# A decoder layer mixing attention and short convolution, with gated feed-forward

A Trainium2 kernel in raw Bass, and a series of changes to it. Each change is traced through the code, then its result is given.

The kernel carries 512 prompt columns and 8 sample columns together (T = 520) through one layer. The sync queue streams weight units into `wraw`, the Scalar engine makes the high part `whi`, the Vector engine the remainder `wlo`, and the Tensor engine multiplies high and low parts into PSUM. Each of the 8 head pairs takes 12 weight units, and the attention of pair `a`, in steps `g`, is interleaved with the units of the next pair; the attention of the last pair runs beside the first output projection. The Pool queue loads cached keys, cached values, biases and residual tiles and sums squares. Every engine runs its own program, and only counting semaphores such as `s_prob`, `s_qb` and `s_key` order one engine against another.

## The inputs

The reference program's inputs, by name, type and shape:

~~~text
x_prompt: float32 [1, 512, 2048]
x_sample: float32 [8, 1, 2048]
p_prompt: float32 [1, 1, 512, 256]
p_sample: float32 [1, 8, 1, 256]
cache_k: float32 [1, 8, 256, 16, 64]
cache_v: float32 [1, 8, 256, 16, 64]
state_conv: float32 [1, 8, 2, 1024]
rel_bias: float32 [32, 16]
g_mix: float32 [1, 2048]
w_in: float32 [1, 2048, 6144]
q_norm: float32 [1, 64]
k_norm: float32 [1, 64]
conv_w: float32 [1, 3, 1024]
g_attn_out: float32 [1, 1024]
g_conv_out: float32 [1, 1024]
w_out: float32 [1, 2048, 2048]
g_ffn: float32 [1, 2048]
w_gate: float32 [1, 2048, 5632]
w_up: float32 [1, 2048, 5632]
w_down: float32 [1, 5632, 2048]
g_ple: float32 [1, 2048]
w_ple_gate: float32 [1, 2048, 2048]
w_ple_proj: float32 [1, 256, 2048]
~~~

## The kernel

This version passes the check below. Parts that the changes do not touch are left out, as marked.

~~~python
from contextlib import ExitStack
import numpy as np
import concourse.bass as bass
from concourse import mybir
F32 = mybir.dt.float32
F32R = mybir.dt.float32r
ALU = mybir.AluOpType
ACT = mybir.ActivationFunctionType
X = mybir.AxisListType.X
P = 128
D_MODEL, SEQ, DEC, PAST = 2048, 512, 8, 256
HEADS, HD = 16, 64
D_ATTN = HEADS * HD
D_CONV = D_MODEL - D_ATTN
D_FF, D_PLE = 5632, 256
BUCKETS, MAX_EXACT, MAX_DIST = 32, 16, 2048
DIL_STEPS, DILATIONS = 128, (1, 4, 16)
EPS = 1e-6
MASKED = -1e30
T = SEQ + DEC
HALF = T // 2
KT = D_MODEL // P
KA = D_ATTN // P
KC = D_CONV // P
QB = SEQ // P
KU = 8
UNIT = KU * P
RAW, HILO = 2, 4
CHUNK = 11
CHUNKS = D_FF // P // CHUNK
DOWN = (6, 5)
KCACHE = PAST // P
KP = D_PLE // P
BIAS_W = 640
ROW_W = PAST + 1
V_, K_, Q_, H_, C_, B_ = 2 * D_ATTN, D_ATTN, 0, 3 * D_ATTN, 3 * D_ATTN + 2 * D_CONV, 3 * D_ATTN + D_CONV
KINDS = (V_, K_, Q_, H_, C_, B_)
PAIR_UNITS = 2 * len(KINDS)
U_CONV = KA * PAIR_UNITS
U_ATTN = U_CONV + KT
U_FFN = U_ATTN + KT
CHUNK_UNITS = 4 * CHUNK + 2 * KT
U_PLE = U_FFN + CHUNKS * CHUNK_UNITS
PT = 4
U_GATE = U_PLE + KT // PT
T_CONV = KA * len(KINDS)
T_ATTN = T_CONV + KT
T_FFN = T_ATTN + KT
CHUNK_TILES = 2 * CHUNK + KT
T_PLE = T_FFN + CHUNKS * CHUNK_TILES
T_GATE = T_PLE + KT
ROWS = dict(mix=0, ffn=KT, ple=2 * KT, attn=3 * KT, conv=3 * KT + KA, taps=3 * KT + KA + KC)
ROWS["q"] = ROWS["taps"] + 3 * KC
ROWS["k"] = ROWS["q"] + 1
N_ROWS = ROWS["k"] + 1
SQ_X = KT
SQ_CONV = SQ_X + 2 * (KC + KA - 1)
SQ_ATTN = SQ_X + 2 * (KC + KA)
SQ_FFN = SQ_ATTN + 2 * KT
SQ_PLE = SQ_FFN + 2 * KT
N_X, N_CONV, N_ATTN, N_FFN, N_PLE = range(1, 6)
CONSTANTS = 13
PIECES = 8
XP = KT // PIECES
START_SPLITS = (2, 5, 9, 12)
# ... lines 66 to 81 left out
    def __init__(self, first, per=0, turn=0):
        assert first % HILO == 0 and per % HILO == 0
        self.first, self.per, self.turn = first, per, turn
    def count(self, u):
        return self.turn * self.per + (self.first + u + 1)
    def landed(self, u):
        return self.turn * (16 * self.per // RAW) + 16 * ((self.first + u) // RAW + 1)
def build(nc, x_prompt, x_sample, p_prompt, p_sample, cache_k, cache_v, state_conv, rel_bias, g_mix,
# ... lines 90 to 94 left out
    xt_dram = nc.dram_tensor("xt_dram", (P, KT, T), F32, kind="Internal").ap()
    bias_dram = nc.dram_tensor("bias_dram", (HEADS, BIAS_W), F32, kind="Internal").ap()
    skew_dram = nc.dram_tensor("skew_dram", (HEADS, P, SEQ), F32, kind="Internal").ap()
    row_dram = nc.dram_tensor("row_dram", (KA, DEC, 2, ROW_W), F32, kind="Internal").ap()
    ctx = ExitStack()
    def sem(name):
        return ctx.enter_context(nc.semaphore(name))
    def sb(name, shape, dt=F32, scope=None):
        return (scope or ctx).enter_context(nc.sbuf_tensor(name, shape, dt))
# ... lines 104 to 112 left out
    rstd = sb("rstd", [P, T])
    gsq = sb("gsq", [P, T])
    tmp = sb("tmp", [P, 4, T])
    headsum = sb("headsum", [P, P])
    half_mask = sb("half_mask", [P, 2])
    state_t = sb("state_t", [P, KC, 2 * DEC])
    row = tmp[0:2 * DEC, 3, 0:ROW_W]
    conv, gate_t, sq, qk_rstd = (tmp[:, n, :] for n in range(4))
    res, act_t, acc_h = tmp[:, 0:2, :], tmp[:, 2, :], tmp[:, 3, :]
    mixers = ExitStack()
    sums = sb("sums", [P, 2, T], scope=mixers)
    acc_conv, acc_attn = sums[:, 0, :], sums[:, 1, :]
    rstd_attn = acc_conv
# ... lines 126 to 137 left out
    small_nat = sb("small_nat", [DEC + 2, 3, P], scope=mix)
    u_t = sb("u_t", [P, 2 + T], scope=mix)
    skew = sb("skew", [P, 2, SEQ], scope=mix)
    prob = sb("prob", [P, 2, SEQ], scope=mix)
    pthi = sb("pthi", [P, QB, 2, P], F32R, mix)
    ptlo = sb("ptlo", [P, QB, 2, P], F32R, mix)
    stats = sb("stats", [P, 3], scope=mix)
    kv = sb("kv", [P, DEC * KCACHE, P], scope=mix)
    qkv_s = sb("qkv_s", [P, 3, DEC], scope=mix)
    kq_s = sb("kq_s", [P, DEC], scope=mix)
    kq_pair = sb("kq_pair", [P, DEC, 2], scope=mix)
    key_sc = sb("key_sc", [P, KCACHE, 2 * DEC], scope=mix)
    row_bias = sb("row_bias", [2 * DEC, ROW_W], scope=mix)
    row_stats = sb("row_stats", [2 * DEC, 3], scope=mix)
    new_diag = sb("new_diag", [2 * DEC, 2 * DEC], scope=mix)
    p_cols = sb("p_cols", [P, 3, 2 * DEC], scope=mix)
    out_s = sb("out_s", [P, DEC, 2], scope=mix)
    mix.close()
    start = ExitStack()
    x_nat = sb("x_nat", [P, QB, D_MODEL], scope=start)
# ... lines 158 to 182 left out
    acc = ctx.enter_context(nc.psum_tensor("acc", [P, 2, 2, 512], F32))
    aux = ctx.enter_context(nc.psum_tensor("aux", [P, 4, 512], F32))
    BANK_S, BANK_D, BANK_T, BANK_O = range(4)
    def halves(tile):
        return tile.rearrange("p (h t) -> p h t", h=2)
    def acc_of(slot):
        return acc[:, slot, :, 0:HALF]
# ... lines 190 to 208 left out
    s_nat, s_natsb, s_vhi, s_v2 = sem("nat_transposed"), sem("nat_copied"), sem("v_hi"), sem("v_split")
    s_u, s_tap, s_conv = sem("u_ready"), sem("conv_tap"), sem("conv_ready")
    s_ident, s_sqs, s_zero, s_pad = (sem("identity_cleared"), sem("squares_step"), sem("squares_cleared"),
                                     sem("u_padded"))
    d_v, d_k, d_small = sem("v_stored"), sem("k_stored"), sem("small_stored")
    l_skew = sem("skew_landed")
    s_score, s_biased, s_nmax, s_exp = sem("scores"), sem("biased"), sem("row_max_negated"), sem("exponentials")
    s_rden, s_prob, s_pt, s_pthi, s_pt2, s_pv, s_o = (sem("row_sum_inverted"), sem("probabilities"),
                                                      sem("probs_transposed"), sem("probs_hi"), sem("probs_split"),
                                                      sem("values_weighted"), sem("attention_read"))
    l_kc, l_vc, l_row = sem("cached_k_landed"), sem("cached_v_landed"), sem("row_bias_landed")
    s_qb, s_mul, s_key, s_str, s_row, s_sexp, s_pc, s_spv, s_out = (
        sem("q_spread"), sem("keys_times_q"), sem("key_scores"), sem("samples_transposed"),
        sem("row_step"), sem("row_exponentials"), sem("prob_columns"), sem("cached_values_weighted"),
        sem("sample_step"))
    s_nsum, s_nroot, s_ninv = sem("norm_summed"), sem("norm_root"), sem("norm_rstd")
    l_res = [sem(f"residual_landed{i}") for i in range(2)]
    s_h = sem("h_tile_summed")
    s_sig, s_f, s_fhi, s_f2 = sem("sigmoid"), sem("hidden_step"), sem("hidden_hi"), sem("hidden_split")
# ... lines 228 to 232 left out
    FIRST = Span(0)
# ... lines 234 to 236 left out
        def load(at, u, w, k0, nk, col, width=P):
            if not (at.first + u < RAW):
                sp.wait_ge(s_wlo, at.count(u) - RAW)
                sp.sem_inc(s_freed, 1)
            sp.dma_start(wraw[:, u % RAW, 0:nk * width].rearrange("p (k m) -> p k m", k=nk),
                         w[k0 * P:(k0 + nk) * P, bass.ds(col, width)].rearrange("(k p) m -> p k m", p=P)
                         ).then_inc(landed[u % RAW], 16)
        def pair(at, j):
            for n, kind in enumerate(KINDS):
                load(at, 2 * n, w_in, 0, KU, j * P + kind)
                load(at, 2 * n + 1, w_in, KU, KU, j * P + kind)
# ... lines 248 to 261 left out
        def chunk_of(first, row0, col0):
            with sp.Fori(0, CHUNK) as f:
                at = Span(first, 4, f)
                for n, w in enumerate((w_gate, w_up)):
                    load(at, 2 * n, w, 0, KU, f * P + col0)
                    load(at, 2 * n + 1, w, KU, KU, f * P + col0)
            with sp.Fori(0, KT // 2) as i:
                at = Span(first + 4 * CHUNK, 4, i)
                for b in range(2):
                    load(at, b, w_down, row0, DOWN[0], i * (2 * P) + b * P)
                for b in range(2):
                    load(at, 2 + b, w_down, row0 + DOWN[0], DOWN[1], i * (2 * P) + b * P)
# ... lines 274 to 283 left out
    def _(pe):
# ... lines 285 to 302 left out
        def spread_sum(lhs, tile):
            for h in range(2):
                done = mm(aux[:, BANK_S + h, 0:HALF], lhs[:, :], tile[:, h * HALF:(h + 1) * HALF], start=True, stop=True)
            return done
        def products(out, hi, lo, rhi, rlo, begin, end):
            mm(out, hi, rhi, start=begin, stop=False)
            mm(out, hi, rlo, start=False, stop=False)
            return mm(out, lo, rhi, start=False, stop=end)
        def attention(a, g):
# ... lines 312 to 325 left out
            if 1 <= g <= 8:
# ... lines 327 to 329 left out
                else:
                    pe.wait_ge(s_pt2, 8 * a + c)
                pe.wait_ge(s_prob, 8 * a + (c + 1))
                for kb in range(c % QB + 1):
                    done = nc.tensor.transpose(aux[:, BANK_T, kb * P:(kb + 1) * P],
                                               prob[:, c % 2, kb * P:(kb + 1) * P], ident[:, :])
                done.then_inc(s_pt, 1)
            if g <= 7:
# ... lines 338 to 341 left out
                else:
                    pe.wait_ge(s_biased, 8 * a + g)
                rows = slice(e * HD, (e + 1) * HD)
                done = products(aux[:, BANK_S, 0:(qb + 1) * P],
                                qhi[rows, qb * P:(qb + 1) * P], qlo[rows, qb * P:(qb + 1) * P],
                                khi[rows, 0:(qb + 1) * P], klo[rows, 0:(qb + 1) * P], True, True)
                done.then_inc(s_score, 1)
            if g in (1, 2):
                if g == 1:
                    pe.wait_ge(s_cols, 3 * a + 3)
                if g == 2:
                    pe.wait_ge(s_mul, 2 * a + 1)
                for b in range(4):
                    n = 4 * (g - 1) + b
                    done = nc.tensor.transpose(aux[:, BANK_D, b * P:(b + 1) * P],
                                               qkv_s[:, 0, n:n + 1].broadcast_to([P, P]), ident[:, :])
                done.then_inc(s_qb, 1)
            if g == 5:
                pe.wait_ge(s_key, 4 * a + 4)
                for t in range(KCACHE):
                    nc.tensor.transpose(aux[0:2 * DEC, BANK_D, t * P:(t + 1) * P], key_sc[:, t, :], ident[:, :])
                mm(aux[0:2 * DEC, BANK_D, PAST:PAST + 1], kq_pair[:, :, :], ones[:, 0:1],
                   start=True, stop=True).then_inc(s_str, 1)
            if g == 7:
                pe.wait_ge(s_row, 5 * a + 5)
                mm(aux[:, BANK_D, KCACHE * 2 * DEC:(KCACHE + 1) * 2 * DEC], ones[0:2 * DEC, :], new_diag[:, :],
                   start=True, stop=True)
                for t in range(KCACHE):
                    done = nc.tensor.transpose(aux[:, BANK_D, t * 2 * DEC:(t + 1) * 2 * DEC],
                                               row[:, t * P:(t + 1) * P], ident[0:2 * DEC, 0:2 * DEC])
                done.then_inc(s_str, 1)
            if g == 8:
                pe.wait_ge(s_pc, a + 1)
                pe.wait_ge(l_vc, 16 * a + 16)
                for b in range(DEC):
                    for t in range(KCACHE):
                        done = mm(aux[:, BANK_D, 2 * b:2 * b + 2], kv[:, KCACHE * b + t, :],
                                  p_cols[:, t, 2 * b:2 * b + 2], start=t == 0, stop=t == KCACHE - 1)
                done.then_inc(s_spv, 1)
        def heads(j, a, g):
            if g == 9:
                if a is not None:
                    pe.wait_ge(s_biased, 8 * a + 8)
                    pe.wait_ge(s_out, 4 * a + 4)
                pe.wait_ge(s_sq, 2 * j + 1)
                spread_sum(headsum, sq).then_inc(s_ssq, 1)
# ... lines 388 to 427 left out
        def transpose_x(t):
            if t % XP == 0:
                pe.wait_ge(l_x[t // XP], 16)
            if t >= 4:
                pe.wait_ge(s_xt, t - 3)
            for b in range(QB):
                done = nc.tensor.transpose(aux[:, t % 4, b * P:(b + 1) * P], x_nat[:, b, t * P:(t + 1) * P], ident[:, :])
            done.then_inc(s_tr0, 1)
        def transpose_later(n):
            transpose_x(KU + n)
# ... lines 438 to 486 left out
        def transpose_p():
            pe.wait_ge(l_p, 32)
            for t in range(KP):
                for q in range(QB):
                    nc.tensor.transpose(aux[:, BANK_T + t, q * P:(q + 1) * P], p_nat[:, q, t * P:(t + 1) * P],
                                        ident[:, :])
            for t in range(KP):
                done = nc.tensor.transpose(aux[:, BANK_S, t * DEC:(t + 1) * DEC],
                                           ps_nat[:, t * P:(t + 1) * P], ident[0:DEC, 0:DEC])
            done.then_inc(s_ptr, 1)
        def f_tile(at, c, f, fresh=False):
            for n in range(2):
                pe.wait_ge(s_read, f * 2 + (T_FFN + c * CHUNK_TILES + n - 1))
                for part in range(2):
                    unit(at, 2 * n + part, xhi, xlo, range(part * KU, (part + 1) * KU), n, part == 0, part == 1,
                         (s_x, 2 * KT + 1 + part * KU) if fresh and n == 0 else None)
                    if fresh and n == 0 and part == 0:
                        transpose_p()
                    if fresh and n == 1 and part == 0:
                        pe.wait_ge(s_p2, KP)
                        pe.wait_ge(s_sqs, SQ_FFN)
                        spread_sum(ones, acc_h).then_inc(s_nsum, 1)
# ... lines 509 to 544 left out
        def transpose_y(n):
            pe.wait_ge(s_y, n * 2)
            nc.tensor.transpose(aux[0:DEC, BANK_D, 0:P], y_t[:, SEQ:T], ident[:, :])
            for b in range(QB):
                done = nc.tensor.transpose(aux[:, BANK_S, b * P:(b + 1) * P], y_t[:, b * P:(b + 1) * P], ident[:, :])
            done.then_inc(s_ytr, 1)
# ... lines 551 to 569 left out
    def _(act):
        on = nc.scalar.activation
        def split(at, u):
            act.wait_ge(landed[u % RAW], at.landed(u))
            if not (at.first + u < HILO):
                act.wait_ge(s_unit, at.count(u) - HILO)
            on(whi[:, u % HILO, :], wraw[:, u % RAW, :], ACT.Copy).then_inc(s_whi, 1)
        def root_of(tile, width):
            return on(halves(tile[:, :]), aux_sum, ACT.Sqrt, bias=EPS, scale=1.0 / width)
        def attention(a, g):
            if 1 <= g <= 8:
                c = g - 1
                w = (c % QB + 1) * P
                act.wait_ge(s_pt, 8 * a + (c + 1))
                if c >= 2:
                    act.wait_ge(s_pv, 4 * a + c // 2)
                on(pthi[:, 0:c % QB + 1, c % 2, :], aux[:, BANK_T, 0:w].rearrange("p (k f) -> p k f", f=P), ACT.Copy
                   ).then_inc(s_pthi, 1)
            if g <= 7:
                w = (g % QB + 1) * P
                act.wait_ge(s_nmax, 8 * a + (g + 1))
                on(prob[:, g % 2, 0:w], prob[:, g % 2, 0:w], ACT.Exp, bias=stats[:, 0:1],
                   accum_out=stats[:, 1:2]).then_inc(s_exp, 1)
            if g == 5:
                act.wait_ge(s_row, 5 * a + 2)
                on(row[:, :], row[:, :], ACT.Exp, bias=row_stats[:, 0:1], accum_out=row_stats[:, 1:2]
                   ).then_inc(s_sexp, 1)
        def q_hi(j):
            act.wait_ge(s_qk, 2 * j + 2)
            on(qhi[:, :], q_t[:, 0:SEQ], ACT.Copy).then_inc(s_qkhi, 1)
        def heads(j, a, g, last):
            if g == 7:
                if a is not None:
# ... lines 603 to 605 left out
            if g == 9:
# ... lines 607 to 613 left out
                if a is not None:
                    act.wait_ge(s_score, 8 * a + 8)
                on(khi[:, :], k_t[:, 0:SEQ], ACT.Copy).then_inc(s_qkhi, 1)
            if g == 10:
# ... lines 618 to 620 left out
                if a is not None:
                    act.wait_ge(d_v, 16 * j)
                    act.wait_ge(d_small, 64 * j)
                on(v_nat[:, :, :], aux[:, BANK_T, :].rearrange("p (b f) -> p b f", b=QB), ACT.Copy).then_inc(s_natsb, 1)
                on(small_nat[0:DEC, 0, :], aux[0:DEC, BANK_O, 0:P], ACT.Copy).then_inc(s_natsb, 1)
                if a is not None:
# ... lines 627 to 631 left out
            if g == 11:
                act.wait_ge(s_nat, 2 * j + 2)
                if a is not None:
                    act.wait_ge(d_k, 16 * j)
                on(k_nat[:, :, :], aux[:, BANK_T, :].rearrange("p (b f) -> p b f", b=QB), ACT.Copy).then_inc(s_natsb, 1)
                on(small_nat[0:DEC, 1, :], aux[0:DEC, BANK_O, P:2 * P], ACT.Copy).then_inc(s_natsb, 1)
                on(small_nat[0:DEC + 2, 2, :], aux[0:DEC + 2, BANK_O, 2 * P:3 * P], ACT.Copy).then_inc(s_natsb, 1)
        def pair(at, j, a, last=False):
            for g in range(PAIR_UNITS):
                split(at, g + HILO)
                if a is None and g == 4:
                    act.wait_ge(s_nsum, N_X)
                    root_of(rstd, D_MODEL).then_inc(s_nroot, 1)
                if a is not None:
                    attention(a, g)
                heads(j, a, g, last)
                if last and g == 10:
                    act.wait_ge(s_unit, U_CONV - 1)
                    for c in range(KC - 1):
                        act.wait_ge(s_conv, c + 1)
                        conv_hi(c)
        def conv_hi(c):
            operand_hi(c, hid[:, KA + c, :], ROWS["conv"] + c).then_inc(s_xhi, 1)
        def operand_hi(m, source, gain):
            return on(xhi[:, m, :], source, ACT.Copy, scale=cols[:, bass.ds(gain, 1)])
        act.dma_start(mix_rows[:, :], g_mix[0].rearrange("(t p) -> t p", p=P)).then_inc(l_mix, 16)
        act.dma_start(xs_nat[:, :], x_sample[:, 0, :]).then_inc(l_xs, 16)
        for g in range(1, PIECES):
            at_g = slice(g * XP * P, (g + 1) * XP * P)
            act.dma_start(x_nat[:, :, at_g], x_prompt[0, :, at_g].rearrange("(b p) f -> p b f", p=P)
                          ).then_inc(l_x[g], 16)
        act.wait_ge(s_tr0, 1)
        on(cols[:, 0:KT], acc[:, 1, 1, 0:KT], ACT.Copy).then_inc(s_cp0, 1)
        act.wait_ge(s_tr0, 2)
        on(hid[:, :, SEQ:T], acc[:, 1, 0, 0:KT * DEC].rearrange("p (t b) -> p t b", b=DEC), ACT.Copy).then_inc(s_cp0, 1)
        def square_x(t):
            if t >= 4:
                act.wait_ge(s_sqs, t - 3)
            act.wait_ge(s_xt, t + 1)
            on(tmp[:, t % 4, :], hid[:, t, :], ACT.Square).then_inc(s_xsq, 1)
        for t in range(KT):
            act.wait_ge(s_tr0, t + 3)
# ... lines 674 to 682 left out
        on(cols[:, KT:N_ROWS], acc[:, 1, 1, 384:384 + N_ROWS - KT], ACT.Copy).then_inc(s_cp0, 1)
        on(state_t[:, :, :], acc[:, 1, 0, 384:512].rearrange("p (t b) -> p t b", t=KC), ACT.Copy).then_inc(s_cp0, 1)
        on(bias_sb.rearrange("h (a w) -> h a w", a=2), acc[0:HEADS, 1, :, 0:BIAS_W // 2], ACT.Copy).then_inc(s_cp0, 1)
        pair(FIRST, 0, None)
        with act.Fori(0, KA - 2) as a:
            pair(Span(PAIR_UNITS, PAIR_UNITS, a), a + 1, a)
        pair(Span((KA - 1) * PAIR_UNITS), KA - 1, KA - 2, last=True)
        at = Span(U_CONV)
        act.wait_ge(s_conv, KC)
        conv_hi(KC - 1)
        q_hi(KA - 1)
        for i in range(KT):
            split(at, i + HILO)
            if i == 0:
                act.wait_ge(s_nsum, N_CONV)
                on(rstd[:, 0:HALF], aux[:, BANK_D, 0:HALF], ACT.Sqrt, bias=EPS, scale=1.0 / D_CONV)
                on(rstd[:, HALF:T], aux[:, BANK_O, 0:HALF], ACT.Sqrt, bias=EPS, scale=1.0 / D_CONV).then_inc(s_nroot, 1)
            if 1 <= i <= PAIR_UNITS:
                attention(KA - 1, i - 1)
            if i < KA - 1:
                operand_hi(KC + i, hid[:, i, :], ROWS["attn"] + i).then_inc(s_xhi, 1)
            if i == 11:
                act.wait_ge(s_o, 2 * KA)
                act.wait_ge(s_out, 4 * KA)
                operand_hi(KT - 1, hid[:, KA - 1, :], ROWS["attn"] + KA - 1).then_inc(s_xhi, 1)
            if i == 14:
                act.wait_ge(s_nsum, N_ATTN)
# ... lines 710 to 763 left out
        def copy_y(n, slot):
            act.wait_ge(s_ytr, n)
            on(y_nat[:, slot, :, :], aux[:, BANK_S, :].rearrange("p (b f) -> p b f", b=QB), ACT.Copy).then_inc(s_ycp, 1)
            on(ys_nat[:, slot, :], aux[0:DEC, BANK_D, 0:P], ACT.Copy).then_inc(s_ycp, 1)
# ... lines 768 to 793 left out
    def _(dve):
        V = nc.vector
        def split(at, u):
            dve.wait_ge(s_whi, at.count(u))
            V.tensor_tensor(wlo[:, u % HILO, :], wraw[:, u % RAW, :], whi[:, u % HILO, :].bitcast(F32),
                            ALU.subtract).then_inc(s_wlo, 1)
        def scaled(out, slot, by):
            return V.tensor_tensor(halves(out), acc_of(slot), halves(by[:, :]), ALU.mult)
        def operand_lo(m, source, gain):
            return V.scalar_tensor_tensor(xlo[:, m, :], source, cols[:, bass.ds(gain, 1)],
                                          xhi[:, m, :].bitcast(F32), ALU.mult, ALU.subtract)
        def attention(a, g):
            if 1 <= g <= 8:
                c = g - 1
                w = (c % QB + 1) * P
                dve.wait_ge(s_pthi, 8 * a + (c + 1))
                V.tensor_tensor(ptlo[:, 0:c % QB + 1, c % 2, :], aux[:, BANK_T, 0:w].rearrange("p (k f) -> p k f", f=P),
                                pthi[:, 0:c % QB + 1, c % 2, :].bitcast(F32), ALU.subtract).then_inc(s_pt2, 1)
            if g == 5 or g == 9:
                e = (g - 5) // 4
                dve.wait_ge(s_pv, 4 * a + 2 * (e + 1))
                V.tensor_copy(hid[e * HD:(e + 1) * HD, a, 0:SEQ], aux[e * HD:(e + 1) * HD, BANK_O, :]).then_inc(s_o, 1)
            if g <= 7:
# ... lines 817 to 820 left out
                if g >= 2:
                    dve.wait_ge(s_pt, 8 * a + (g - 1))
                dve.wait_ge(s_score, 8 * a + (g + 1))
                V.scalar_tensor_tensor(buf, aux[:, BANK_S, 0:w], HD ** -0.5, skew[:, e, SEQ - w:SEQ],
                                       ALU.mult, ALU.add).then_inc(s_biased, 1)
                dve.wait_ge(s_biased, 8 * a + (g + 1))
                V.tensor_reduce(stats[:, 0:1], buf, X, ALU.max, negate=True).then_inc(s_nmax, 1)
            if g <= 7:
                buf = prob[:, g % 2, 0:(g % QB + 1) * P]
                dve.wait_ge(s_exp, 8 * a + (g + 1))
                V.reciprocal(stats[:, 2:3], stats[:, 1:2]).then_inc(s_rden, 1)
                dve.wait_ge(s_rden, 8 * a + (g + 1))
                V.tensor_scalar(buf, buf, stats[:, 2:3], None, ALU.mult).then_inc(s_prob, 1)
            if g == 1:
                dve.wait_ge(s_qb, 2 * a + 1)
                dve.wait_ge(l_kc, 16 * a + 16)
                keys_times_q(0).then_inc(s_mul, 1)
            if g == 2:
                dve.wait_ge(s_qb, 2 * a + 2)
                keys_times_q(1).then_inc(s_mul, 1)
            if g == 3:
                dve.wait_ge(s_mul, 2 * a + 2)
                for t in range(KCACHE):
                    V.tensor_reduce(key_sc[:, t, :].rearrange("p (b e) -> p b e", b=DEC),
                                    kv.rearrange("p (b t) (e d) -> p b t e d", t=KCACHE, e=2)[:, :, t, :, :],
                                    X, ALU.add).then_inc(s_key, 1)
                V.tensor_tensor(kq_s[:, :], qkv_s[:, 0, :], qkv_s[:, 1, :], ALU.mult).then_inc(s_key, 1)
                dve.wait_ge(s_key, 4 * a + 3)
                V.tensor_tensor(kq_pair[:, :, :], kq_s[:, :].unsqueeze(2).broadcast_to([P, DEC, 2]),
                                half_mask[:, :].unsqueeze(1).broadcast_to([P, DEC, 2]), ALU.mult).then_inc(s_key, 1)
            if g == 5:
                dve.wait_ge(l_row, 16 * a + 16)
                dve.wait_ge(s_str, 2 * a + 1)
                V.scalar_tensor_tensor(row[:, :], aux[0:2 * DEC, BANK_D, 0:ROW_W], HD ** -0.5, row_bias[:, :],
                                       ALU.mult, ALU.add).then_inc(s_row, 1)
                dve.wait_ge(s_row, 5 * a + 1)
                V.tensor_reduce(row_stats[:, 0:1], row[:, :], X, ALU.max, negate=True).then_inc(s_row, 1)
            if g == 6:
                dve.wait_ge(s_sexp, a + 1)
                V.reciprocal(row_stats[:, 2:3], row_stats[:, 1:2]).then_inc(s_row, 1)
                dve.wait_ge(s_row, 5 * a + 3)
                V.tensor_scalar(row[:, :], row[:, :], row_stats[:, 2:3], None, ALU.mult).then_inc(s_row, 1)
                dve.wait_ge(s_row, 5 * a + 4)
                V.tensor_scalar(new_diag[:, :], ident[0:2 * DEC, 0:2 * DEC], row[:, PAST:PAST + 1], None,
                                ALU.mult).then_inc(s_row, 1)
            if g == 7:
                dve.wait_ge(s_str, 2 * a + 2)
                V.tensor_copy(p_cols.rearrange("p t c -> p (t c)"), aux[:, BANK_D, 0:3 * 2 * DEC]).then_inc(s_pc, 1)
            if g == 8:
                dve.wait_ge(s_pc, a + 1)
                V.tensor_tensor(out_s[:, :, :], qkv_s[:, 2, :].unsqueeze(2).broadcast_to([P, DEC, 2]),
                                p_cols[:, KCACHE, :].rearrange("p (b e) -> p b e", b=DEC), ALU.mult).then_inc(s_out, 1)
                dve.wait_ge(s_out, 4 * a + 1)
                dve.wait_ge(s_spv, a + 1)
                V.tensor_tensor(out_s[:, :, :], out_s[:, :, :],
                                aux[:, BANK_D, 0:2 * DEC].rearrange("p (b e) -> p b e", b=DEC), ALU.add).then_inc(s_out, 1)
                dve.wait_ge(s_out, 4 * a + 2)
                for e in range(2):
                    V.tensor_copy(hid[e * HD:(e + 1) * HD, a, SEQ:T], out_s[e * HD:(e + 1) * HD, :, e]).then_inc(s_out, 1)
        def keys_times_q(e):
            part = kv.rearrange("p (b t) f -> p b t f", t=KCACHE)[:, 4 * e:4 * e + 4, :, :]
            return V.tensor_tensor(part, part, aux[:, BANK_D, :].rearrange("p (b f) -> p b f", b=4)
                                   .unsqueeze(2).broadcast_to([P, 4, KCACHE, P]), ALU.mult)
        def norm_q(j):
            norm_head(q_t, ROWS["q"], 2 * j + 1)
            V.tensor_copy(qkv_s[:, 0, :], q_t[:, SEQ:T]).then_inc(s_cols, 1)
            V.tensor_copy(qkv_s[:, 2, :], v_t[:, SEQ:T]).then_inc(s_cols, 1)
            dve.wait_ge(s_vhi, j + 1)
            V.tensor_tensor(vlo[:, :, :], v_nat[:, :, :], vhi[:, :, :].bitcast(F32), ALU.subtract).then_inc(s_v2, 1)
            dve.wait_ge(s_qkhi, 2 * j + 2)
            V.tensor_tensor(qlo[:, :], q_t[:, 0:SEQ], qhi[:, :].bitcast(F32), ALU.subtract).then_inc(s_qk2, 1)
        def heads(j, a, g, last):
            if a is None and g == 5:
                dve.wait_ge(d_bias, 16)
                V.memset(u_t[:, 0:2], 0.0).then_inc(s_pad, 1)
                dve.wait_ge(s_nroot, N_X)
                V.reciprocal(rstd[:, :], rstd[:, :]).then_inc(s_ninv, 1)
                dve.wait_ge(s_ninv, N_X)
                dve.wait_ge(s_read, 2)
                for tile in (v_t, k_t):
                    V.tensor_tensor(tile[:, :], tile[:, :], rstd[:, :], ALU.mult).then_inc(s_vk, 1)
            if g == 1:
                dve.wait_ge(s_unit, 12 * j + 2)
                if a is None:
                    V.tensor_copy(halves(v_t[:, :]), acc_of(0)).then_inc(s_read, 1)
# ... lines 906 to 933 left out
            if g == 10:
                def tap(t):
                    return cols[:, bass.ds(j + (ROWS["taps"] + t * KC), 1)]
# ... lines 937 to 941 left out
                for n, t in enumerate((1, 0)):
# ... lines 943 to 945 left out
                    V.scalar_tensor_tensor(conv[:, SEQ:T], old[:, :, t], tap(t), conv[:, SEQ:T],
                                           ALU.mult, ALU.add).then_inc(s_tap, 1)
                if not last:
                    norm_q(j)
            if g == 11:
                dve.wait_ge(s_unit, 12 * j + 12)
                scaled(gate_t[:, :], 1, rstd).then_inc(s_read, 1)
                dve.wait_ge(s_read, 6 * j + 6)
                dve.wait_ge(s_tap, 5 * j + 5)
                if a is None:
                    dve.wait_ge(d_spill, 64)
                V.tensor_tensor(hid[:, j + KA, :], conv[:, :], gate_t[:, :], ALU.mult).then_inc(s_conv, 1)
        def norm_head(tile, gain, n):
            dve.wait_ge(s_root, n + 1)
            V.reciprocal(qk_rstd[:, :], qk_rstd[:, :]).then_inc(s_inv, 1)
            dve.wait_ge(s_inv, n + 1)
            V.scalar_tensor_tensor(tile[:, :], tile[:, :], cols[:, gain:gain + 1], qk_rstd[:, :],
                                   ALU.mult, ALU.mult).then_inc(s_qk, 1)
            dve.wait_ge(s_qk, n + 1)
        def pair(at, j, a, last=False):
            for g in range(PAIR_UNITS):
                split(at, g + HILO)
                if a is not None:
                    attention(a, g)
                heads(j, a, g, last)
                if last and g == 10:
                    for c in range(KC - 1):
                        conv_lo(c)
        def conv_lo(c):
            dve.wait_ge(s_xhi, KT + c + 1)
            operand_lo(c, hid[:, KA + c, :], ROWS["conv"] + c).then_inc(s_x, 1)
        V.memset(ones[:, :], 1.0).then_inc(s_const, 1)
        V.memset(rel[BUCKETS:BUCKETS + 1, :], 1.0).then_inc(s_const, 1)
        V.memset(acc_conv, 0.0).then_inc(s_const, 1)
        V.memset(acc_attn, 0.0).then_inc(s_const, 1)
        for e in range(2):
            for d in range(2):
                V.memset(headsum[e * HD:(e + 1) * HD, d * HD:(d + 1) * HD], float(e == d)).then_inc(s_const, 1)
                V.memset(half_mask[e * HD:(e + 1) * HD, d:d + 1], float(e == d)).then_inc(s_const, 1)
        for t in range(KT):
# ... lines 986 to 988 left out
            gain = cols[:, ROWS["mix"] + t:ROWS["mix"] + t + 1]
            V.tensor_scalar(xhi[:, t, :], hid[:, t, :], gain, None, ALU.mult).then_inc(s_xhi, 1)
            dve.wait_ge(s_xhi, t + 1)
            operand_lo(t, hid[:, t, :], ROWS["mix"] + t).then_inc(s_x, 1)
            if t in START_SPLITS:
                split(FIRST, START_SPLITS.index(t))
        dve.wait_ge(s_const, CONSTANTS)
        pair(FIRST, 0, None)
        with dve.Fori(0, KA - 2) as a:
            pair(Span(PAIR_UNITS, PAIR_UNITS, a), a + 1, a)
        pair(Span((KA - 1) * PAIR_UNITS), KA - 1, KA - 2, last=True)
        at = Span(U_CONV)
        conv_lo(KC - 1)
        norm_q(KA - 1)
        for i in range(KT):
            m = (KA + i) % KT
            split(at, i + HILO)
            if i == 0:
                dve.wait_ge(s_nroot, N_CONV)
                V.reciprocal(rstd[:, :], rstd[:, :]).then_inc(s_ninv, 1)
                dve.wait_ge(s_ninv, N_CONV)
            dve.wait_ge(s_unit, U_CONV + i + 1)
            if i > 0:
                dve.wait_ge(s_h, i)
            scaled(act_t[:, :], i % 2, rstd).then_inc(s_read, 1)
            dve.wait_ge(s_read, T_CONV + i + 1)
            dve.wait_ge(l_res[i % 2], 16 * (i // 2 + 1))
            V.tensor_tensor(hid[:, m, :], act_t[:, :], res[:, i % 2, :], ALU.add).then_inc(s_h, 1)
            if 1 <= i <= PAIR_UNITS:
                attention(KA - 1, i - 1)
            if i < KA - 1 or i == 11:
                t = min(i, KA - 1)
                dve.wait_ge(s_xhi, KT + KC + t + 1)
                operand_lo(KC + t, hid[:, t, :], ROWS["attn"] + t).then_inc(s_x, 1)
            if i == KT - 1:
                dve.wait_ge(s_nroot, N_ATTN)
                V.reciprocal(rstd_attn[:, :], rstd_attn[:, :]).then_inc(s_ninv, 1)
        dve.wait_ge(s_ninv, N_ATTN)
        for part in range(2):
            with dve.Fori(0, 2) as i:
                at = Span(U_ATTN + 8 * part, 4, i)
                for b in range(4):
                    m = i * 4 + (8 * part + b)
                    split(at, b + HILO)
                    dve.wait_ge(s_unit, m + (U_ATTN + 1))
                    dve.wait_ge(s_h, m + KT)
                    scaled(act_t[:, :], b % 2, rstd_attn).then_inc(s_read, 1)
                    dve.wait_ge(s_read, m + (T_ATTN + 1))
                    V.tensor_tensor(hid[:, m, :], act_t[:, :], hid[:, m, :], ALU.add).then_inc(s_h, 1)
                    if part == 0:
                        dve.wait_ge(s_xhi, m + (2 * KT + 1))
                        operand_lo(m, hid[:, m, :], m + ROWS["ffn"]).then_inc(s_x, 1)
        for m in range(KT // 2, KT):
            dve.wait_ge(s_xhi, 2 * KT + m + 1)
            operand_lo(m, hid[:, m, :], ROWS["ffn"] + m).then_inc(s_x, 1)
        def f_tile(at, c, f, fresh=False):
            n = f + c * CHUNK
# ... lines 1046 to 1128 left out
    def _(pool):
        G = nc.gpsimd
        def apart():
            pool.sem_inc(s_passed, 1)
        def add_squares(total, tile, before):
            pool.wait_ge(s_sqs, before)
            G.tensor_tensor(gsq[:, :], tile, tile, ALU.mult).then_inc(s_sqs, 1)
            pool.wait_ge(s_sqs, before + 1)
            G.tensor_tensor(total, total, gsq[:, :], ALU.add).then_inc(s_sqs, 1)
        def load_keys(a):
            pool.dma_start(kv[:, :, :], cache_k[0].rearrange("b (t p) h d -> p (b t) (h d)", p=P)[
                :, :, bass.ts(a, P)]).then_inc(l_kc, 16)
        def load_bias(a):
            pool.dma_start(row_bias[:, :], row_dram[a].rearrange("b e i -> (b e) i")).then_inc(l_row, 16)
        def load_skew(a):
            pool.dma_start(skew[:, :, :], skew_dram[bass.ds(a * 2, 2)].rearrange("e p y -> p e y")).then_inc(l_skew, 16)
        def load_values(a):
            pool.wait_ge(s_key, 4 * a + 2)
            apart()
            pool.dma_start(kv[:, :, :], cache_v[0].rearrange("b (t p) h d -> p (b t) (h d)", p=P)[
                :, :, bass.ts(a, P)]).then_inc(l_vc, 16)
        def attention(a):
            load_values(a)
            pool.wait_ge(s_row, 5 * a + 1)
            apart()
            load_bias(a + 1)
            pool.wait_ge(s_spv, a + 1)
            apart()
            load_keys(a + 1)
            pool.wait_ge(s_biased, 8 * a + 8)
            apart()
            load_skew(a + 1)
            pool.wait_ge(s_o, 2 * a + 2)
            pool.wait_ge(s_out, 4 * a + 4)
            add_squares(acc_attn, hid[:, a, :], 4 * a + (SQ_X + 2))
        def store_rows(j):
# ... lines 1165 to 1185 left out
        def gains(name, count, source):
            first = ROWS[name] - KT
            pool.dma_start(gain_rows[first:first + count, :], source).then_inc(l_rows, 16)
# ... lines 1189 to 1210 left out
        def store_skew(first, last):
            shifted = bias_dram[first:last, P - 1:P - 1 + SEQ]
            shifted = bass.AP(tensor=shifted.tensor, offset=shifted.offset,
                              ap=[[BIAS_W, last - first], [-1, P], [1, SEQ]])
            pool.dma_start(skew_dram[first:last], shifted).then_inc(d_skew, 16)
# ... lines 1216 to 1228 left out
        for n in range(4):
            pool.wait_ge(s_unit, 4 + n)
            pool.dma_start(xt_dram[:, n * 4:(n + 1) * 4, :], hid[:, n * 4:(n + 1) * 4, :]).then_inc(d_spill, 16)
        for n in range(1, KA):
            pool.wait_ge(s_unit, 7 + min(n, 4))
            store_skew(2 * n, 2 * n + 2)
        pool.dma_start(conv_sample[0, :, 0, :], state_conv[0, :, 1, :]).then_inc(d_state, 16)
        store_rows(0)
        pool.wait_ge(s_conv, 1)
        add_squares(acc_conv, hid[:, KA, :], SQ_X)
        pool.wait_ge(d_skew, 16 * KA)
        with pool.Fori(0, KA - 1) as a:
            attention(a)
            store_rows(a + 1)
            pool.wait_ge(s_conv, a + 2)
            add_squares(acc_conv, hid[:, a + (KA + 1), :], 4 * a + (SQ_X + 4))
        for i in range(KT):
            if i < 2:
                pool.wait_ge(s_conv, KC)
            else:
                pool.wait_ge(s_h, i - 1)
            pool.dma_start(res[:, i % 2, :], xt_dram[:, (KA + i) % KT, :]).then_inc(l_res[i % 2], 16)
            if i == 6:
                load_values(KA - 1)
            if i == 12:
                pool.wait_ge(s_o, 2 * KA)
                pool.wait_ge(s_out, 4 * KA)
                add_squares(acc_attn, hid[:, KA - 1, :], SQ_CONV)
        G.memset(acc_h, 0.0).then_inc(s_zero, 1)
# ... lines 1258 to 1285 left out
def kernel(**inputs):
# ... lines 1287 to 1294 left out
    args = [nc.dram_tensor(n, a.shape, mybir.dt.from_np(a.dtype), kind="ExternalInput").ap()
# ... lines 1296 to 1299 left out
    args += [nc.dram_tensor(f"out_{n}", s, F32, kind="ExternalOutput").ap() for n, s in outs.items()]
# ... lines 1301 to 1304 left out
~~~

## The check

Each version is built for the chip and then run in the instruction-level simulator with its race detector on. The run must end, and the outputs must be finite and agree with the reference within bounds. A version can fail by a data race (a PSUM bank conflict among them), a semaphore race, a deadlock, NaN or inf, wrong values, a read of memory that it has not written, or a refusal by the build. The simulator fills memory that was never written with NaN and refuses most reads of bytes that still belong to an earlier tile.

## Change 1, to the kernel above

~~~diff
--- before.py
+++ after.py
@@ -116,6 +116,7 @@
     headsum = sb("headsum", [P, P])
     half_mask = sb("half_mask", [P, 2])
     state_t = sb("state_t", [P, KC, 2 * DEC])
+    qdiag = tmp[:, 3, 0:4 * P].rearrange("p (b f) -> p b f", b=4)
     row = tmp[0:2 * DEC, 3, 0:ROW_W]
     conv, gate_t, sq, qk_rstd = (tmp[:, n, :] for n in range(4))
     res, act_t, acc_h = tmp[:, 0:2, :], tmp[:, 2, :], tmp[:, 3, :]
@@ -217,8 +218,8 @@
                                                       sem("probs_transposed"), sem("probs_hi"), sem("probs_split"),
                                                       sem("values_weighted"), sem("attention_read"))
     l_kc, l_vc, l_row = sem("cached_k_landed"), sem("cached_v_landed"), sem("row_bias_landed")
-    s_qb, s_mul, s_key, s_str, s_row, s_sexp, s_pc, s_spv, s_out = (
-        sem("q_spread"), sem("keys_times_q"), sem("key_scores"), sem("samples_transposed"),
+    s_qd, s_qb, s_mul, s_key, s_str, s_row, s_sexp, s_pc, s_spv, s_out = (
+        sem("q_diagonal"), sem("q_spread"), sem("keys_times_q"), sem("key_scores"), sem("samples_transposed"),
         sem("row_step"), sem("row_exponentials"), sem("prob_columns"), sem("cached_values_weighted"),
         sem("sample_step"))
     s_nsum, s_nroot, s_ninv = sem("norm_summed"), sem("norm_root"), sem("norm_rstd")
@@ -347,15 +348,10 @@
                                 khi[rows, 0:(qb + 1) * P], klo[rows, 0:(qb + 1) * P], True, True)
                 done.then_inc(s_score, 1)
             if g in (1, 2):
-                if g == 1:
-                    pe.wait_ge(s_cols, 3 * a + 3)
                 if g == 2:
                     pe.wait_ge(s_mul, 2 * a + 1)
-                for b in range(4):
-                    n = 4 * (g - 1) + b
-                    done = nc.tensor.transpose(aux[:, BANK_D, b * P:(b + 1) * P],
-                                               qkv_s[:, 0, n:n + 1].broadcast_to([P, P]), ident[:, :])
-                done.then_inc(s_qb, 1)
+                pe.wait_ge(s_qd, 2 * a + g)
+                mm(aux[:, BANK_D, :], ones[:, :], qdiag[:, :, :], start=True, stop=True).then_inc(s_qb, 1)
             if g == 5:
                 pe.wait_ge(s_key, 4 * a + 4)
                 for t in range(KCACHE):
@@ -803,6 +799,8 @@
             return V.scalar_tensor_tensor(xlo[:, m, :], source, cols[:, bass.ds(gain, 1)],
                                           xhi[:, m, :].bitcast(F32), ALU.mult, ALU.subtract)
         def attention(a, g):
+            if g == 0:
+                diagonals(a, 0)
             if 1 <= g <= 8:
                 c = g - 1
                 w = (c % QB + 1) * P
@@ -825,16 +823,11 @@
                                        ALU.mult, ALU.add).then_inc(s_biased, 1)
                 dve.wait_ge(s_biased, 8 * a + (g + 1))
                 V.tensor_reduce(stats[:, 0:1], buf, X, ALU.max, negate=True).then_inc(s_nmax, 1)
-            if g <= 7:
-                buf = prob[:, g % 2, 0:(g % QB + 1) * P]
-                dve.wait_ge(s_exp, 8 * a + (g + 1))
-                V.reciprocal(stats[:, 2:3], stats[:, 1:2]).then_inc(s_rden, 1)
-                dve.wait_ge(s_rden, 8 * a + (g + 1))
-                V.tensor_scalar(buf, buf, stats[:, 2:3], None, ALU.mult).then_inc(s_prob, 1)
             if g == 1:
                 dve.wait_ge(s_qb, 2 * a + 1)
                 dve.wait_ge(l_kc, 16 * a + 16)
                 keys_times_q(0).then_inc(s_mul, 1)
+                diagonals(a, 1)
             if g == 2:
                 dve.wait_ge(s_qb, 2 * a + 2)
                 keys_times_q(1).then_inc(s_mul, 1)
@@ -848,6 +841,12 @@
                 dve.wait_ge(s_key, 4 * a + 3)
                 V.tensor_tensor(kq_pair[:, :, :], kq_s[:, :].unsqueeze(2).broadcast_to([P, DEC, 2]),
                                 half_mask[:, :].unsqueeze(1).broadcast_to([P, DEC, 2]), ALU.mult).then_inc(s_key, 1)
+            if g <= 7:
+                buf = prob[:, g % 2, 0:(g % QB + 1) * P]
+                dve.wait_ge(s_exp, 8 * a + (g + 1))
+                V.reciprocal(stats[:, 2:3], stats[:, 1:2]).then_inc(s_rden, 1)
+                dve.wait_ge(s_rden, 8 * a + (g + 1))
+                V.tensor_scalar(buf, buf, stats[:, 2:3], None, ALU.mult).then_inc(s_prob, 1)
             if g == 5:
                 dve.wait_ge(l_row, 16 * a + 16)
                 dve.wait_ge(s_str, 2 * a + 1)
@@ -877,6 +876,11 @@
                 dve.wait_ge(s_out, 4 * a + 2)
                 for e in range(2):
                     V.tensor_copy(hid[e * HD:(e + 1) * HD, a, SEQ:T], out_s[e * HD:(e + 1) * HD, :, e]).then_inc(s_out, 1)
+        def diagonals(a, e):
+            dve.wait_ge(s_cols, 3 * a + 3)
+            V.tensor_tensor(qdiag[:, :, :], ident[:, :].unsqueeze(1).broadcast_to([P, 4, P]),
+                            qkv_s[:, 0, 4 * e:4 * e + 4].unsqueeze(2).broadcast_to([P, 4, P]),
+                            ALU.mult).then_inc(s_qd, 1)
         def keys_times_q(e):
             part = kv.rearrange("p (b t) f -> p b t f", t=KCACHE)[:, 4 * e:4 * e + 4, :, :]
             return V.tensor_tensor(part, part, aux[:, BANK_D, :].rearrange("p (b f) -> p b f", b=4)
~~~

The change spreads q through a ones matmul over `qdiag`, a new view of `tmp[:, 3]` filled by `diagonals`, and places the `s_prob` block after the `keys_times_q` steps. Two things are to be checked: whether every use of `qdiag`, `qk_rstd` and `row` is ordered against the others on their shared bytes, and whether the waits on `s_qd`, `s_qb`, `s_mul` and `s_prob` form no cycle.

`qk_rstd`, `qdiag` and `row` all lie in `tmp[:, 3]`. `norm_head` waits for its last read of `qk_rstd` through `s_qk` before `norm_q` issues the copies that raise `s_cols`, and `diagonals` waits for `s_cols` at `3 * a + 3`. The second fill follows the wait for `s_qb` at `2 * a + 1`, raised when the first `mm` completes. `row` is written at g == 5, after the Vector engine's g == 2 wait for `s_qb` at `2 * a + 2`, so both reads are over. The next pair's `spread_sum(headsum, sq)` stands behind `pe.wait_ge(s_out, 4 * a + 4)`, raised at g == 8. The shared bytes are ordered.

`s_qd` reaches 2a+1 at g == 0 and 2a+2 at g == 1, the two counts awaited. At step g the Tensor engine needs `s_prob` at 8a+g, raised in the Vector engine's step g-1. At g == 2 its `mm` needs `s_mul` 2a+1 and `s_qd` 2a+2, both from Vector step 1. The Vector engine's `s_qb` waits refer to Tensor steps 1 and 2. Each wait points to earlier work, so no cycle forms.

Verdict: it passes the check.

Result: the version passed the check.

## Change 2, on top of change 1

~~~diff
--- before.py
+++ after.py
@@ -827,7 +827,6 @@
                 dve.wait_ge(s_qb, 2 * a + 1)
                 dve.wait_ge(l_kc, 16 * a + 16)
                 keys_times_q(0).then_inc(s_mul, 1)
-                diagonals(a, 1)
             if g == 2:
                 dve.wait_ge(s_qb, 2 * a + 2)
                 keys_times_q(1).then_inc(s_mul, 1)
~~~

The change removes the call `diagonals(a, 1)` that followed `keys_times_q(0)` in the Vector engine's `attention`. Two things are to be checked: whether `s_qd` reaches the `2 * a + g` that the Tensor engine awaits at `g == 2`, and whether `qdiag` holds columns 4 to 7 of `qkv_s[:, 0, :]` when the second `mm` into `BANK_D` reads it.

Each call of `diagonals` raises `s_qd` by one, and `attention` now calls it once per head pair, at g == 0. Take a = 0. `s_qd` is 1, so the Tensor engine's g == 1 wait passes, and its `mm` raises `s_qb` to 1. The Vector engine runs `keys_times_q(0)` and raises `s_mul` to 1.

At g == 2 the Tensor engine passes `pe.wait_ge(s_mul, 2 * a + 1)` and then needs `s_qd` at 2 * 0 + 2 = 2; the count is 1. The Vector engine at g == 2 needs `s_qb` at 2, and that second increment belongs to the held `mm`. The next call of `diagonals` is in `attention(1, 0)`, on the next loop trip, behind this very wait. The circle is closed and both engines stop.

`qdiag` was filled at g == 0 from `qkv_s[:, 0, 0:4]` and is not refilled with columns 4 to 7. The second `mm` would spread columns 0 to 3 again. That fault of values is not reached, because the wait on `s_qd` stands before the `mm`.

Verdict: it deadlocks.

Result: the version deadlocked.

~~~text
DeadlockException: Deadlock detected!
simulate(): machine quiescent with 13 timeline(s) still parked — deadlock:
  Core 0: DVE waits for PE, PE waits for DVE.
  The program has branches, so an instruction said to be still to come may never run.
  Core 0: DVE is stuck at I-7533 (TensorTensor, kernel.py:885): q_spread (Sem171) is 1 and must be >= 2. PE I-1639 (Matmult, kernel.py:354) adds 1 on each pass of its loop, and PE is stuck in that loop at I-1704; 3 more instructions would add to it.
  Core 0: PE is stuck at I-1704 (Matmult, kernel.py:354): q_diagonal (Sem170) is 1 and must be >= 2. DVE I-7468 (TensorTensor, kernel.py:880) adds 1 on each pass of its loop, and DVE is stuck in that loop at I-7533; 2 more instructions would add to it.
[cut]
~~~

## Change 3, on top of change 1

~~~diff
--- before.py
+++ after.py
@@ -799,8 +799,6 @@
             return V.scalar_tensor_tensor(xlo[:, m, :], source, cols[:, bass.ds(gain, 1)],
                                           xhi[:, m, :].bitcast(F32), ALU.mult, ALU.subtract)
         def attention(a, g):
-            if g == 0:
-                diagonals(a, 0)
             if 1 <= g <= 8:
                 c = g - 1
                 w = (c % QB + 1) * P
~~~

The change removes the call `diagonals(a, 0)` at `g == 0` from the Vector engine's `attention` and keeps `diagonals(a, 1)` at `g == 1`. Two things are to be checked: whether `s_qd` can reach `2 * a + 1` before the Vector engine waits for `s_qb` at `2 * a + 1`, and whether `qdiag` holds columns 0 to 3 of `qkv_s[:, 0, :]` for the first `mm`.

The one call left is `diagonals(a, 1)`, placed after `keys_times_q(0)` and so after `dve.wait_ge(s_qb, 2 * a + 1)`. Take a = 0. Step 0 completes on all engines: scores, exponentials, and `s_prob` at 1. At g == 1 the Tensor engine passes its `s_prob` wait, transposes, issues the next scores, and reaches `pe.wait_ge(s_qd, 2 * a + g)`, which asks for 1 while the count is 0.

The Vector engine at g == 1 gets past `s_pthi` 1 and `s_score` 2, both supplied by work ahead of that wait. It then needs `s_qb` at 1, which the held `mm` raises. The first increment of `s_qd` stands behind this wait, and the first increment of `s_qb` stands behind the wait for `s_qd`. Neither engine can move.

As for the contents, `tmp[:, 3]` still holds the `qk_rstd` that `norm_q(0)` used. `diagonals(0, 1)` would write columns 4 to 7 only, so the first `mm` would never see columns 0 to 3. This second fault is not reached, since the `mm` is never released.

Verdict: it deadlocks.

Result: the version deadlocked.

~~~text
DeadlockException: Deadlock detected!
simulate(): machine quiescent with 11 timeline(s) still parked — deadlock:
  Core 0: PE waits for DVE, DVE waits for PE.
  The program has branches, so an instruction said to be still to come may never run.
  Core 0: PE is stuck at I-1639 (Matmult, kernel.py:354): q_diagonal (Sem170) is 0 and must be >= 1. DVE I-7504 (TensorTensor, kernel.py:879) would add 1, but comes 3 instructions after I-7497, where DVE is stuck; 2 more instructions would add to it.
  Core 0: DVE is stuck at I-7497 (EventSemaphore, just before kernel.py:884): q_spread (Sem171) is 0 and must be >= 1. PE I-1639 (Matmult, kernel.py:354) would add 1, but PE is stuck at it; 3 more instructions would add to it.
[cut]
~~~
